# Output-projection phase: earlier loads of the w_out blocks, a new order for the second half of the products, and earlier preparation of the first FFN weights

A Trainium2 kernel in Tile, reviewed for correctness before it was run.

## The reference

~~~python
import jax, jax.numpy as jnp
from jax import lax
import numpy as np
D_MODEL = 1024
BATCH = 1
SEQ = 1024
DEPTH = 1
CHUNK = 64
LEFT_CHUNKS = 8
BAND = (LEFT_CHUNKS + 1) * CHUNK
ATT_HEADS = 8
ATT_HEAD_DIM = 64
ATT_WIDTH = ATT_HEADS * ATT_HEAD_DIM
MAX_REL_DIST = 128
SGU_CHUNK = 128
SGU_GROUPS = 4
SGU_WIDTH = 512
SGU_GROUP_DIM = SGU_WIDTH // SGU_GROUPS
N_BRANCHES = 2
IN_WIDTH = 3 * ATT_WIDTH + 2 * SGU_WIDTH + N_BRANCHES * D_MODEL
D_FF = -(-(8 * D_MODEL) // (3 * 256)) * 256
EPS = 1e-6
kernel_name = "hybrid_chunk_attn_sgu_block"
def rmsnorm(x, g):
    xf = x.astype(jnp.float32)
    xf = xf * lax.rsqrt(jnp.mean(xf * xf, axis=-1, keepdims=True) + EPS)
    return (xf * g.astype(jnp.float32)).astype(x.dtype)
def layernorm(x, g, b):
    xf = x.astype(jnp.float32)
    mu = jnp.mean(xf, axis=-1, keepdims=True)
    var = jnp.mean(jnp.square(xf - mu), axis=-1, keepdims=True)
    y = (xf - mu) * lax.rsqrt(var + EPS) * g.astype(jnp.float32) + b.astype(jnp.float32)
    return y.astype(x.dtype)
def chunked_rel_attention(q, k, v, rel_bias):
    B, S, H, Dh = q.shape
    nc = S // CHUNK
    pad = LEFT_CHUNKS * CHUNK
    qc = q.reshape(B, nc, CHUNK, H, Dh)
    kp = jnp.pad(k, ((0, 0), (pad, 0), (0, 0), (0, 0)))
    vp = jnp.pad(v, ((0, 0), (pad, 0), (0, 0), (0, 0)))
    band_idx = jnp.arange(nc)[:, None] * CHUNK + jnp.arange(BAND)[None, :]
    kb = kp[:, band_idx]
    vb = vp[:, band_idx]
    scores = jnp.einsum('bcqhd,bckhd->bhcqk', qc, kb).astype(jnp.float32) * (Dh ** -0.5)
    q_pos = pad + jnp.arange(CHUNK)
    k_pos = jnp.arange(BAND)
    rel = jnp.clip(q_pos[:, None] - k_pos[None, :], -MAX_REL_DIST, MAX_REL_DIST) + MAX_REL_DIST
    bias = rel_bias.astype(jnp.float32)[:, rel]
    scores = scores + bias[None, :, None, :, :]
    key_chunk = jnp.arange(nc)[:, None] - LEFT_CHUNKS + (k_pos // CHUNK)[None, :]
    valid = key_chunk >= 0
    scores = jnp.where(valid[None, None, :, None, :], scores, jnp.float32(-1e30))
    probs = jax.nn.softmax(scores, axis=-1).astype(v.dtype)
    out = jnp.einsum('bhcqk,bckhd->bcqhd', probs, vb)
    return out.reshape(B, S, H * Dh)
def spatial_gating(u, v, ln_g, ln_b, w_s, b_s):
    B, S, _ = v.shape
    ng = S // SGU_CHUNK
    v = layernorm(v, ln_g, ln_b)
    vg = v.reshape(B, ng, SGU_CHUNK, SGU_GROUPS, SGU_GROUP_DIM)
    causal = jnp.tril(jnp.ones((SGU_CHUNK, SGU_CHUNK), dtype=bool))
    w = jnp.where(causal[None], w_s, jnp.zeros_like(w_s))
    mixed = jnp.einsum('gts,bnsgd->bntgd', w, vg) + b_s.T[None, None, :, :, None]
    return u * mixed.reshape(B, S, SGU_WIDTH)
def setup_inputs(seed: int = 0) -> dict:
    key = jax.random.key(seed)
    ks = jax.random.split(key, 16)
    f32 = jnp.float32
    def nrm(k, shape, scale):
        return jax.random.normal(k, shape, f32) * scale
    x = nrm(ks[0], (BATCH, SEQ, D_MODEL), 1.0)
    norm_mix = 1.0 + nrm(ks[1], (DEPTH, D_MODEL), 0.02)
    w_in = nrm(ks[2], (DEPTH, D_MODEL, IN_WIDTH), D_MODEL ** -0.5)
    att_rel_bias = nrm(ks[3], (DEPTH, ATT_HEADS, 2 * MAX_REL_DIST + 1), 0.1)
    sgu_norm_gain = 1.0 + nrm(ks[4], (DEPTH, SGU_WIDTH), 0.02)
    sgu_norm_bias = nrm(ks[5], (DEPTH, SGU_WIDTH), 0.02)
    sgu_w = nrm(ks[6], (DEPTH, SGU_GROUPS, SGU_CHUNK, SGU_CHUNK), 0.5 * SGU_CHUNK ** -0.5)
    sgu_b = 1.0 + nrm(ks[7], (DEPTH, SGU_GROUPS, SGU_CHUNK), 0.02)
    w_br_att = nrm(ks[8], (DEPTH, ATT_WIDTH, D_MODEL), ATT_WIDTH ** -0.5)
    w_br_sgu = nrm(ks[9], (DEPTH, SGU_WIDTH, D_MODEL), SGU_WIDTH ** -0.5)
    b_gate = nrm(ks[10], (DEPTH, N_BRANCHES, D_MODEL), 0.02)
    w_out = nrm(ks[11], (DEPTH, D_MODEL, D_MODEL), D_MODEL ** -0.5)
    norm_ffn = 1.0 + nrm(ks[12], (DEPTH, D_MODEL), 0.02)
    w_ffn_in = nrm(ks[13], (DEPTH, D_MODEL, 2 * D_FF), D_MODEL ** -0.5)
    w_ffn_out = nrm(ks[14], (DEPTH, D_FF, D_MODEL), D_FF ** -0.5)
    norm_final = 1.0 + nrm(ks[15], (D_MODEL,), 0.02)
    return {"x": x, "norm_mix": norm_mix, "w_in": w_in, "att_rel_bias": att_rel_bias,
            "sgu_norm_gain": sgu_norm_gain, "sgu_norm_bias": sgu_norm_bias,
            "sgu_w": sgu_w, "sgu_b": sgu_b, "w_br_att": w_br_att, "w_br_sgu": w_br_sgu,
            "b_gate": b_gate, "w_out": w_out, "norm_ffn": norm_ffn,
            "w_ffn_in": w_ffn_in, "w_ffn_out": w_ffn_out, "norm_final": norm_final}
def reference(x, norm_mix, w_in, att_rel_bias, sgu_norm_gain, sgu_norm_bias, sgu_w, sgu_b,
              w_br_att, w_br_sgu, b_gate, w_out, norm_ffn, w_ffn_in, w_ffn_out, norm_final):
    B, S, D = x.shape
    h = x
    for l in range(DEPTH):
        xn = rmsnorm(h, norm_mix[l])
        proj = xn @ w_in[l]
        q, k, v, u, vs, gate_logits = jnp.split(
            proj, np.cumsum([ATT_WIDTH, ATT_WIDTH, ATT_WIDTH, SGU_WIDTH, SGU_WIDTH]).tolist(), axis=-1)
        q = q.reshape(B, S, ATT_HEADS, ATT_HEAD_DIM)
        k = k.reshape(B, S, ATT_HEADS, ATT_HEAD_DIM)
        v = v.reshape(B, S, ATT_HEADS, ATT_HEAD_DIM)
        att = chunked_rel_attention(q, k, v, att_rel_bias[l])
        sgu = spatial_gating(jax.nn.gelu(u), jax.nn.gelu(vs), sgu_norm_gain[l], sgu_norm_bias[l],
                             sgu_w[l], sgu_b[l])
        br_att = att @ w_br_att[l]
        br_sgu = sgu @ w_br_sgu[l]
        gates = jax.nn.sigmoid(gate_logits.reshape(B, S, N_BRANCHES, D) + b_gate[l])
        merged = gates[:, :, 0] * br_att + gates[:, :, 1] * br_sgu
        h = h + merged @ w_out[l]
        hn = rmsnorm(h, norm_ffn[l])
        g, up = jnp.split(hn @ w_ffn_in[l], 2, axis=-1)
        h = h + (jax.nn.silu(g) * up) @ w_ffn_out[l]
    return rmsnorm(h, norm_final)
_first_inputs = setup_inputs
def setup_inputs(seed=0):
    import zlib
    import numpy as np
    out = dict(_first_inputs(seed))
    spreads = {}
    factors = {'norm_mix': 5.586,
     'att_rel_bias': 22.663,
     'sgu_norm_gain': 62.274,
     'sgu_norm_bias': 56.36,
     'sgu_b': 23.324,
     'b_gate': 8.0,
     'norm_ffn': 17.117,
     'norm_final': 8.203}
    for name, (base, spread) in spreads.items():
        noise = np.random.default_rng([zlib.crc32(name.encode()), seed]).standard_normal(out[name].shape)
        drawn = base * np.exp(spread * noise) if base else spread * noise
        out[name] = __import__('jax').numpy.asarray(drawn.astype(out[name].dtype))
    for name, factor in factors.items():
        out[name] = (out[name] * factor).astype(out[name].dtype)
    return out
_narrow_inputs = setup_inputs
def setup_inputs(seed=0):
    out = dict(_narrow_inputs(seed))
    wider = {'att_rel_bias': 4.12,
     'sgu_norm_gain': 3.64,
     'sgu_norm_bias': 3.61,
     'sgu_b': 3.26,
     'norm_final': 3.22}
    for name, times in wider.items():
        mean = out[name].mean()
        out[name] = (mean + times * (out[name] - mean)).astype(out[name].dtype)
    return out
_drawn_inputs = setup_inputs
def setup_inputs(seed=0):
    import zlib
    import numpy as np
    out = dict(_drawn_inputs(seed))
    spreads = {}
    factors = {}
    for name, (base, spread) in spreads.items():
        noise = np.random.default_rng([zlib.crc32(name.encode()), seed]).standard_normal(out[name].shape)
        drawn = base * np.exp(spread * noise) if base else spread * noise
        out[name] = __import__('jax').numpy.asarray(drawn.astype(out[name].dtype))
    for name, factor in factors.items():
        out[name] = (out[name] * factor).astype(out[name].dtype)
    return out
~~~

## The kernel before

This version passed the check below.

Parts that the change does not touch are left out, as marked.

~~~python
from contextlib import ExitStack
from itertools import chain
import numpy as np
import concourse.bass as bass
import concourse.tile as tile
from concourse import mybir
from concourse._compat import with_exitstack
from concourse.masks import make_identity
F32 = mybir.dt.float32
F32R = mybir.dt.float32r
AF = mybir.ActivationFunctionType
OP = mybir.AluOpType
P = 128
D = 1024
S = 1024
KB = D // P
HALF = 512
NT = S // P
HEADS = 8
DH = 64
PAIRS = HEADS // 2
BANDT = 5
GROUPS = 4
DFF = 2816
FB = DFF // P
PARTS = 3
LAST = FB - 6 * PARTS
TAKE_F = (0, 0, 1, 1, 1, 1, 1, 1, 1, 1)
TAKE_G = (0, 2, 1, 1, 1, 3, 2, 2, 2, 2, 2, 1, 1, 1, 1, 1, 1, 2, 1, 1, 2, 0, 3)
VECTOR_LO = "1247"
MAKE_FROM = 32
MADE, AHEAD = 4, 6
LOW_G = ((0, 1, 1, 1, 0, 1, 0, 1, 1, 1, 0, 1, 0, 1, 1, 1, 0, 1, 0, 1, 1), (1, 0, 0, 0, 0, 1, 1, 0, 1, 0, 0, 1, 0, 0, 1, 0, 1, 1, 0, 0, 1))
SHARES = (((4, 5), (4, 4)), ((4, 3), (4, 4)), ((4, 3), (6, 4)), ((4, 4), (3, 3)))
WAKE = 18
SUM_AT, SPREAD_AT = 12, 8
EPS = 1e-6
NEG = -1e30
GELU_A = 0.044715
GELU_C = 0.7978845608028654
@with_exitstack
def encoder_block(ctx: ExitStack, tc: tile.TileContext, xT, w_in, w_v, w_vs, w_att, w_sgu, w_out,
                  w_ffn_in, w_ffn_out, rel, sgu_wT, sgu_rows, sgu_b, vecs, out):
    nc = tc.nc
    PSUM = bass.MemoryType.PSUM
    const = ctx.enter_context(tc.tile_pool(name="const", bufs=1))
    slots = ctx.enter_context(tc.tile_pool(name="slots", bufs=36))
    wpool = ctx.enter_context(tc.tile_pool(name="wpool", bufs=2))
    tmps = ctx.enter_context(tc.tile_pool(name="tmps", bufs=4))
    small = ctx.enter_context(tc.tile_pool(name="small", bufs=4))
    dram = ctx.enter_context(tc.tile_pool(name="dram", bufs=1, space=bass.MemoryType.DRAM))
    mixer = ctx.enter_context(ExitStack())
    more = mixer.enter_context(tc.tile_pool(name="more", bufs=4))
    ps_d = ctx.enter_context(tc.tile_pool(name="ps_d", bufs=2, space=PSUM))
    banks = ctx.enter_context(ExitStack())
    ps_w = banks.enter_context(tc.tile_pool(name="ps_w", bufs=1, space=PSUM))
    ctx.enter_context(tc.manual_schedule())
    def slot(name, shape=(P, S), dt=F32, pool=slots):
        return pool.tile(list(shape), dt, name=name, tag="slot")
    def tmp(name):
        return tmps.tile([P, HALF], F32, name=name, tag="tmp")
    halves = (slice(0, HALF), slice(HALF, S))
    psum = {"wide": ps_w, "dense": [(ps_d, "dense", 2)], "n": 0}
    def dense_ps(name):
# ... lines 65 to 67 left out
        return pool.tile([P, HALF], F32, name=name, tag=tag, bufs=bufs)
    def wide_ps(name, tag, shape=(P, S)):
        if psum["wide"] is None:
            return dense_ps(name)
        return psum["wide"].tile(list(shape), F32, name=name, tag=tag, bufs=1 + (tag == "v"))
# ... lines 73 to 82 left out
    def weight_parts(name, pool=wpool):
        return [pool.tile([P, D], F32R, name=f"{name}_{part}", tag=part) for part in ("hi", "lo")]
    def dma_to(n):
        while state["dma"] < min(n, len(units)):
            u = units[state["dma"]]
            u["raw"] = wpool.tile([P, u["cols"]], F32, name=u["name"] + "_raw", tag="raw")
            nc.sync.dma_start(u["raw"], u["src"])
            state["dma"] += 1
    def split_unit(step):
# ... lines 92 to 95 left out
        for a in range(0, u["cols"], step):
            hi, lo, raw = (u[part][:, a:min(a + step, u["cols"])] for part in ("hi", "lo", "raw"))
            nc.scalar.copy(hi, raw)
            yield 1
            (u["lo_engine"] or nc.gpsimd).tensor_tensor(out=lo, in0=raw, in1=hi.bitcast(F32), op=OP.subtract)
            yield 1
        state["split"] += 1
# ... lines 103 to 189 left out
    vec = const.tile([P, 40], F32, name="vec")
    nc.sync.dma_start(vec, vecs)
    g_mix, g_ffn, g_fin, b_gate = vec[:, 0:8], vec[:, 8:16], vec[:, 16:24], vec[:, 24:40]
    ident = const.tile([P, P], F32, name="ident")
    make_identity(nc, ident)
    ones = const.tile([P, 1], F32, name="ones")
    nc.gpsimd.memset(ones, 1.0)
    minus_half = const.tile([P, NT], F32, name="minus_half")
    nc.gpsimd.memset(minus_half, -0.5)
    def inverse_rms(name, ss, n):
        a = small.tile([P, n], F32, name=name + "_a", tag="rms_a")
        y = small.tile([P, n], F32, name=name + "_y", tag="rms_y")
        t = small.tile([P, n], F32, name=name + "_t", tag="rms_t")
# ... lines 203 to 238 left out
    def load_first(c0, c1):
        s = slice(c0 * P, c1 * P)
        for u in (qw[0], kw[0]):
            if c0 == 0:
                for part in ("raw", "hi", "lo"):
                    u[part] = wpool.tile([P, D], F32 if part == "raw" else F32R, name=u["name"] + part, tag=part)
            nc.sync.dma_start(u["raw"][:, s], u["src"][:, s])
        yield 1
        for u in (qw[0], kw[0]):
            hi, lo, raw = (u[part][:, s] for part in ("hi", "lo", "raw"))
            nc.scalar.copy(hi, raw)
            nc.gpsimd.tensor_tensor(out=lo, in0=raw, in1=hi.bitcast(F32), op=OP.subtract)
    awake = wide_ps("awake", "s")[:, :P]
    warm = small.tile([P, 1], F32, name="warm", tag="warm", bufs=1)
    nc.scalar.activation(warm, ones, AF.Square)
    POOL_SQUARES = (2, 3)
# ... lines 255 to 293 left out
    rstd_tok = const.tile([P, NT], F32, name="rstd_tok")
# ... lines 295 to 353 left out
    def load_bias(h):
        b = apool.tile([P, band], F32, name=f"bias{h}", tag="bias", bufs=3)
# ... lines 356 to 364 left out
    def scores(i):
# ... lines 366 to 380 left out
        p = apool.tile([P, band], F32, name=f"p{i}", tag="p")
        low, tot, inv = (small.tile([P, 1], F32, name=f"{n}{i}", tag=n) for n in ("low", "tot", "inv"))
# ... lines 383 to 394 left out
    def turn(i):
# ... lines 396 to 401 left out
        if t % 2 == 0:
            pairs[h] = apool.tile([P, 2, band], F32R, name=f"pth{i}", tag="pth")
        hi = pairs[h][:, t % 2]
        lo = apool.tile([P, band], F32R, name=f"ptl{i}", tag="ptl")
# ... lines 406 to 442 left out
    def put_values(i):
# ... lines 444 to 449 left out
        low = apool.tile([P, 2 * P], F32, name=f"low{i}", tag="low", bufs=1)[:DH]
# ... lines 451 to 496 left out
    with tc.tile_pool(name="apool", bufs=2) as apool:
# ... lines 498 to 547 left out
    late = mixer.enter_context(tc.tile_pool(name="late", bufs=6))
# ... lines 549 to 555 left out
    def gate_values():
# ... lines 557 to 561 left out
        agg = small.tile([P, NT, 2], F32, name="agg", tag="agg", bufs=1)
        scale = small.tile([P, NT], F32, name="lnr", tag="lnr", bufs=1)
        rest = {}
        def gelu_end(t):
            y = vh[t // 2][:, t % 2]
            drain(rest.pop(t)(y))
            stats = small.tile([P, 6], F32, name=f"stats{t}", tag="stats")
            nc.vector.bn_stats(stats, y)
            nc.vector.bn_aggr(agg[:, t], stats)
        def deviations(t0, n):
            a, s = (small.tile([P, n], F32, name=f"ln{x}{t0}", tag=f"ln{x}") for x in "as")
# ... lines 573 to 659 left out
    def gate_operands():
        raw, tiles = [], None
        for k in range(KB):
            raw.append(slot(f"xn{k}", pool=late if k < 6 else more))
            nc.sync.dma_start(raw[k], xT[k * P:(k + 1) * P, :])
        def norm(k, s):
            last = k == KB - 1
            dst = tmp("xn7")[:, :] if last and s == halves[1] else raw[k][:, s]
            nc.vector.scalar_tensor_tensor(dst, raw[k][:, s], g_mix[:, k:k + 1], rstd[:, s], op0=OP.mult, op1=OP.mult)
            return dst
        xn.append(norm(0, slice(0, S)))
# ... lines 671 to 710 left out
            yield 1
        for k in range(4):
            tiles[k] = [slot(f"t4b22{x}{k}", (P, 2, HALF), F32R, pool=more if k == 3 else late) for x in "hl"]
            put_m("b22", k, at(4 + k, 1), tiles[k], 1)
            yield 1
            put_m("t4", k, at(4 + k, 0), tiles[k], 0)
            yield 1
        put_low(low_m)
    for half, s in enumerate(halves):
        gate_of_first(0, s)
    ending = iter(())
    for j in range(KB):
        if j == 1:
            for n, _ in enumerate(dense(gw[1], xg, early_gate(1))):
                if n % 12 == 11:
                    split_to(units.index(vsw[n // 12]) + 1)
        for n, _ in enumerate(dense(bw[0, j], attT, branch_evac(0, j))):
            if n % 4 == 3:
                next(ending, 0)
        if j == 1:
            ending = gate_values()
            next(ending)
        for g in {4: (0,), 5: (1,), 6: (2, 3)}.get(j, ()):
            mix_positions(g)
            if g == GROUPS - 1:
                ending = gate_operands()
    banks.close()
    ps_f = ctx.enter_context(tc.tile_pool(name="ps_f", bufs=6, space=PSUM))
    psum.update(wide=None, dense=[(ps_f, "dense", 6)] * 6 + [(ps_d, "dense", 2)] * 2, n=-1)
    order_m = [(p[0], int(p[1])) for p in "11 12 21 61 51 71 22 41 31 62 13 52 72 23 42 32 63 53 73 33 43".split()]
    order_m += [(p, j) for j in range(4, KB) for p in "1625734"]
    moving = {"1": "b11", "2": "b21", "3": "b22", "4": "t4", "5": "t1", "6": "t2", "7": "t3"}
    bank_of = {"1": ("c1", True), "2": ("c1", False), "5": ("c3", True), "3": ("c3", False),
               "6": ("c2", True), "7": ("c2", False), "4": ("c2", False)}
    raws_m, parts_m, state_m = {}, {}, {"next": 0}
    live_m = {j: {} for j in range(1, KB)}
    def load_gate(b, j, half=None):
        if j < KB:
            src = w_in[12 + KB * b + j]
            if b:
                raws_m[b, j, half] = places[:, half]
                nc.sync.dma_start(raws_m[b, j, half], src[:, halves[half]])
            else:
                t = wpool.tile([P, D], F32, name=f"wg{b}_{j}", tag="raw")
                nc.sync.dma_start(t, src)
                raws_m[b, j, 0], raws_m[b, j, 1] = (t[:, s] for s in halves)
    def prepare_m(n):
        while state_m["next"] < min(n, len(order_m)):
            i = state_m["next"]
            p, j = order_m[i]
            if i % 2 == 0:
                parts_m[i // 2] = weight_parts(f"wm{i}")
            a11, a12, a21, a22 = (raws_m.get((b, j, half)) for b in range(2) for half in range(2))
            def combine(dst, op, x, y):
                nc.vector.tensor_tensor(out=dst, in0=x, in1=y, op=op)
                return dst
            if p == "6":
                live_m[j]["s3"] = combine(late.tile([P, HALF], F32, name=f"s3_{j}", tag="s3", bufs=1), OP.subtract, a11, a21)
                combine(a21, OP.add, a21, a22)
                src = combine(a11, OP.subtract, a21, a11)
            elif p == "3":
                src = combine(a12, OP.subtract, a12, a11)
            else:
                src = {"1": a11, "2": a12, "4": a22, "5": a21, "7": live_m.get(j, {}).get("s3")}[p]
            c = slice(i % 2 * HALF, (i % 2 + 1) * HALF)
            split([x[:, c] for x in parts_m[i // 2]], src, nc.vector if p in "67" else None)
            if p == "3":
                load_gate(0, j + 2)
            elif p in "54":
                load_gate(1, j + 1, int(p == "4"))
            state_m["next"] += 1
    def product_m(i):
        p, j = order_m[i]
        e = live_m[j]
        name, first = (f"p{p}", True) if p in "12" else bank_of[p]
        if first:
            e[name] = dense_ps(f"m{name}_{j}")
        multiply(e[name], [x[:, i % 2 * HALF:(i % 2 + 1) * HALF] for x in parts_m[i // 2]], right_m[moving[p]], first)
    def collect_m(i):
        p, j = order_m[i]
        e = live_m[j]
        def gate(b, x, src):
            nc.scalar.activation(x, src, AF.Sigmoid, bias=b_gate[:, KB * b + j:KB * b + j + 1])
        def op(engine, out, x, y, op):
            engine.tensor_tensor(out=out, in0=x, in1=y, op=op)
        vector, pool = nc.vector, nc.gpsimd if j < KB - 1 else nc.vector
        def whole():
            js = {2: (0, 1), 3: (2, 3), 5: (4, 5), 6: (6,), 7: (7,)}.get(j, ())
            if js:
                yield 1
                yield from split_merged(0, js)
                yield 1
                yield from split_merged(1, js)
        if p == "1":
            e["s"] = of_branch(1, j - 1, 0) if j < 3 else late.tile([P, HALF], F32, name=f"p1_{j}", tag="p1", bufs=1)
            nc.scalar.copy(e["s"], e["p1"])
        elif p == "2":
            x = tmp(f"ga{j}")
            op(vector, x, e["p2"], e["s"], OP.add)
            yield 1
            gate(0, x, x)
            yield 1
            op(nc.gpsimd, of_branch(0, 0, j), x, of_branch(0, 0, j), OP.mult)
        elif p == "6":
            e["g"] = tmp(f"gb{j}")
            op(vector, e["g"], e["c2"], e["s"], OP.add)
        elif p == "5":
            e["m"] = tmp(f"gd{j}")
            op(vector, e["m"], e["c3"], e["s"], OP.add)
        elif p == "7":
            x = e["m"]
            op(vector, x, e["c2"], x, OP.add)
            yield 1
            gate(1, x, x)
            yield 1
            op(vector, x, x, of_branch(1, 1, j), OP.mult)
        elif p == "3":
            x = e["g"]
            op(vector, x, e["c3"], x, OP.add)
            yield 1
            gate(0, x, x)
            yield 1
            op(pool, x, x, of_branch(0, 1, j), OP.mult)
            yield 1
            op(vector, of_branch(0, 1, j), x, e["m"], OP.add)
        elif p == "4":
            x = tmp(f"gc{j}")
            op(vector, x, e["c2"], e["s"], OP.add)
            yield 1
            gate(1, x, x)
            yield 1
            op(vector, x, x, of_branch(1, 0, j), OP.mult)
            op(vector, of_branch(0, 0, j), x, of_branch(0, 0, j), OP.add)
            yield from whole()
    for j in range(KB):
        for n, _ in enumerate(dense(bw[1, j], sgu, branch_evac(1, j))):
            if n % 6 == 5:
                next(ending, 0)
        if j == KB - 2:
            places = slot("places", (P, 2, HALF), pool=more)
            load_gate(0, 1)
            load_gate(0, 2)
            load_gate(1, 1, 0)
            load_gate(1, 1, 1)
            prepare_m(2)
    raws_w, parts_w = {}, {}
    def load_w(j):
        raws_w[j] = slot(f"wo{j}") if j == 1 else wpool.tile([P, D], F32, name=f"wo{j}", tag="raw")
        nc.sync.dma_start(raws_w[j], w_out[j])
    def split_w(j):
        hi, lo = two_slots(f"wo_{j}") if j in (0, 3, 4, 5) else weight_parts(f"wo_{j}", fpool if j > 5 else wpool)
        parts_w[j] = dict(hi=hi, lo=lo)
        for n, s in enumerate(halves):
            if j < 2:
                split((hi[:, s], lo[:, s]), raws_w[j][:, s], nc.vector if n else None)
            else:
                split_later((hi[:, s], lo[:, s]), raws_w[j][:, s])
    late_w = []
    def later(n, *op):
        late_w.extend(op)
        while len(late_w) > n:
            out, x, y, kind = late_w.pop(0)
            nc.vector.tensor_tensor(out=out, in0=x, in1=y, op=kind)
    def split_later(dst, src):
        hi, lo = dst
        nc.scalar.copy(hi, src)
        later(2, (lo, src, hi.bitcast(F32), OP.subtract))
    drain(ending)
    ending = other_operands_m()
    for i, (p, j) in enumerate(order_m):
        prepare_m(i + 3 + (i == 0))
        if (p, j) == ("2", KB - 1):
            load_w(0)
            load_w(1)
        if (p, j) == ("3", KB - 1):
            split_w(0)
        if (p, j) == ("4", KB - 1):
            load_w(2)
            split_w(1)
        product_m(i)
        for g in pending[:]:
            if next(g, 0) == 0:
                pending.remove(g)
        g = collect_m(i)
        if next(g, 0):
            pending.append(g)
        take(ending, (4, 3, 3, 3, 2, 2)[i] if i < 6 else 0)
    while pending:
        for g in pending[:]:
            if next(g, 0) == 0:
                pending.remove(g)
    mixer.close()
    ffn = ctx.enter_context(ExitStack())
    fpool = ffn.enter_context(tc.tile_pool(name="fpool", bufs=2))
    def ftmp(name):
        return fpool.tile([P, HALF], F32, name=name, tag="ftmp", bufs=6)
    h = []
    h_dram = dram.tile([KB, P, S], F32, name="h_dram")
    act_dram = dram.tile([FB, P, S], F32, name="act_dram")
    def add_squares(acc, x, first, engine):
        if first:
            nc.scalar.activation(acc, x, AF.Square)
            return
        q = tmp("sq")[:, :x.shape[1]]
        nc.scalar.activation(q, x, AF.Square)
        engine.tensor_tensor(out=acc, in0=acc, in1=q, op=OP.add)
    def residual(j):
        if j < KB:
            h.append(slot(f"h{j}"))
            nc.sync.dma_start(h[j], xT[j * P:(j + 1) * P, :])
    def operand(name):
        return [[slot(f"{name}{part}{i}", (P, 2, HALF), F32R) for i in range(2)] for part in "hl"]
    def put(name, k, src, lo_engine):
        split([x[k // 2][:, k % 2] for x in right[name]], src, lo_engine)
    right = {}
    exact = [slot(f"exact{i}", (P, 2, HALF)) for i in range(KB // 2)]
    def normed(k, s, bc, dst):
        nc.vector.scalar_tensor_tensor(dst, h[k][:, s], g_ffn[:, k:k + 1], bc, op0=OP.mult, op1=OP.mult)
    order = [("1", 0)] + [x for f in range(1, AHEAD) for x in (("1", f), ("2", f - 1))] + [("2", AHEAD - 1)]
    for f in range(FB):
        order += [("5", f)] * (f == 0 or f >= AHEAD) + [("6", f), ("3", f), ("7", f)]
        if f + 1 < AHEAD:
            order += [("5", f + 1), ("4", f)]
        elif f + 1 < FB:
            order += [("1", f + 1), ("4", f), ("2", f + 1)]
        else:
            order += [("4", f)]
    raws, sums, parts, state_f, low_f = {}, {}, {}, {"next": 0}, []
    def load_raw(f, i):
        name = f"f{'gu'[i]}{f}"
        t = (wpool, fpool)[f % 2].tile([P, D], F32, name=name, tag="raw")
        nc.sync.dma_start(t, w_ffn_in[i * FB + f])
        raws.setdefault(f, []).append(t)
    def load_pair(f):
        if f < FB:
            load_raw(f, 0)
            load_raw(f, 1)
    def combine(name, op, x, y):
        t = fpool.tile([P, HALF], F32, name=name, tag="sum", bufs=3)
        nc.vector.tensor_tensor(out=t, in0=x, in1=y, op=op)
        return t
    def prepare_to(n):
        while state_f["next"] < min(n, len(order)):
            i = state_f["next"]
            p, f = order[i]
            if i % 2 == 0:
                parts[i // 2] = weight_parts(f"w{i}", (fpool, fpool, wpool, wpool)[i // 2 % 4])
            c = slice(i % 2 * HALF, (i % 2 + 1) * HALF)
            hi, lo = (x[:, c] for x in parts[i // 2])
            state_f["next"] += 1
            if f < MADE:
                while low_f:
                    put_low(low_f)
                for m, part in enumerate((hi, lo)):
                    nc.sync.dma_start(part.bitcast(F32), f_dram[f, int(p) - 1][:, halves[m]])
                continue
            (g0, g1), (u0, u1) = ((x[:, :HALF], x[:, HALF:]) for x in raws[f])
            if p == "5":
                src = sums["s1"] = combine(f"s1_{f}", OP.add, u0, u1)
            elif p == "6":
                src = sums["s2"] = combine(f"s2_{f}", OP.subtract, sums["s1"], g0)
            elif p == "3":
                src = combine(f"s4_{f}", OP.subtract, g1, sums["s2"])
            elif p == "7":
                src = combine(f"s3_{f}", OP.subtract, g0, u0)
            else:
                src = {"1": g0, "2": g1, "4": u1}[p]
            nc.scalar.copy(hi, src)
            while low_f:
                put_low(low_f)
            if p in VECTOR_LO and i < len(order) - 1:
                low_f.append((nc.vector, lo, src, hi.bitcast(F32)))
            else:
                nc.gpsimd.tensor_tensor(out=lo, in0=src, in1=hi.bitcast(F32), op=OP.subtract)
            if p == "4":
                load_pair(f + 2)
    acc = [ftmp("acc0"), ftmp("acc1")]
    def finish_row(j, half):
        x = h[j][:, halves[half]]
        if (j, half) in (order_w[0], order_w[KB]):
            nc.scalar.activation(acc[half], x, AF.Square)
        else:
            q = tmp("sq")
            nc.scalar.activation(q, x, AF.Square)
            later(2, (acc[half], acc[half], q, OP.add))
        if half:
            nc.sync.dma_start(h_dram[j], h[j])
    banks_w = {}
    def product_w(j, half, ks=range(KB)):
        if ks[0] == 0:
            banks_w[j, half] = dense_ps(f"wo{j}_{half}")
        for k in ks:
            for n, (w, x) in enumerate(passes(parts_w[j], k, merged[half][k])):
                nc.tensor.matmul(banks_w[j, half], w, x, start=k == 0 and n == 0, stop=k == KB - 1 and n == 2,
                                 skip_group_check=True)
    def collect_w(j, half):
        dst = h[j][:, halves[half]]
        nc.vector.tensor_tensor(out=dst, in0=dst, in1=banks_w.pop((j, half)), op=OP.add)
        finish_row(j, half)
    residual(0)
    load_w(3)
    def products_of(name, rows, width, put, sums):
        late_lo = []
        def finish_lo():
            for p, t, src in late_lo:
                nc.vector.tensor_tensor(out=t[:, width:2 * width], in0=src, in1=t[:, :width].bitcast(F32), op=OP.subtract)
                put(p, t[:, :2 * width].bitcast(F32))
            late_lo.clear()
        yield 1
        yield 1
        (a11, a12), (a21, a22) = ((t[:, :width], t[:, width:2 * width]) for t in rows)
        s1, s3 = sums()
        for p in "1725634":
            if p == "7":
                nc.vector.tensor_tensor(out=s3, in0=a11, in1=a21, op=OP.subtract)
            elif p == "5":
                nc.vector.tensor_tensor(out=s1, in0=a21, in1=a22, op=OP.add)
            elif p == "6":
                nc.vector.tensor_tensor(out=a11, in0=s1, in1=a11, op=OP.subtract)
            elif p == "3":
                nc.vector.tensor_tensor(out=a12, in0=a12, in1=a11, op=OP.subtract)
            src = {"1": a11, "2": a12, "4": a22, "5": s1, "6": a11, "7": s3, "3": a12}[p]
            t = slot(f"{name}_{p}", dt=F32R)
            nc.scalar.copy(t[:, :width], src)
            finish_lo()
            late_lo.append((p, t, src))
            yield 1
        finish_lo()
        yield 1
    rows_f = {}
    def load_rows_f(f):
        rows_f[f] = []
        for i in range(2):
            name = f"m{'gu'[i]}{f}"
            t = slot(name) if f % 2 else fpool.tile([P, D], F32, name=name, tag="raw")
            nc.sync.dma_start(t, w_ffn_in[i * FB + f])
            rows_f[f].append(t)
    load_rows_f(0)
    f_dram = dram.tile([MADE, 7, P, D], F32, name="f_dram")
    def weights_f():
        for f in range(MADE):
            yield from products_of(f"fw{f}", rows_f.pop(f), HALF,
                                   lambda p, t: nc.sync.dma_start(f_dram[f, int(p) - 1], t),
                                   lambda: [fpool.tile([P, HALF], F32, name=f"fws{n}_{f}", tag="sum", bufs=3)
                                            for n in range(2)])
    def first_operands(k):
        if k % 4 == 0:
            right[("b11", "b21")[k // 4]] = operand(("b11", "b21")[k // 4])
        blk = exact[k // 2][:, k % 2]
        normed(k, halves[0], bc, blk)
        split_later([x[k % 4 // 2][:, k % 2] for x in right[("b11", "b21")[k // 4]]], blk)
    order_w = [(j, 0) for j in range(KB)] + [(j, 1) for j in (6, 7, 0, 3, 4, 5, 1, 2)]
    making = weights_f()
    for i, (j, half) in enumerate(order_w):
        n = i - KB
        if 0 < i < 5:
            load_w(i + 3)
        if i < 6:
            split_w(i + 2)
        if i in (0, 4, 8):
            load_rows_f(i // 4 + 1)
        if i == 0:
            for m in range(2):
                product_w(m, 0, range(KB - 1))
        product_w(j, half, (KB - 1,) if i < 2 else range(KB))
        if i == 9:
            nc.scalar.activation(warm, ones, AF.Silu)
            load_pair(4)
        if n == 1:
            later(0)
            cols = inverse_rms("rms2_0", sum_features("ss2_0", acc[0], 4), 4)
        if n == 2:
            bc = dense_ps("bc2_0")
            spread(cols, bc, 4)
        if i:
            collect_w(*order_w[i - 1])
        for k in ((), (), (0, 1), (2,), (3, 4), (5, 6), (7,), ())[n] if n >= 0 else ():
            first_operands(k)
        take(making, 3 if i else 0)
        residual(i + 1)
        if n == 5:
            prepare_to(4)
    collect_w(*order_w[-1])
    later(0)
    drain(making)
    load_pair(5)
    live = {}
    def product(i):
        p, f = order[i]
        e = live.setdefault(f, {})
        name, first = bank_of[p]
        if first:
            e[name] = dense_ps(f"{name}_{f}")
        multiply(e[name], [x[:, i % 2 * HALF:(i % 2 + 1) * HALF] for x in parts[i // 2]],
                 [[x[k // 2][:, k % 2] for x in right[moving[p]]] for k in range(4)], first)
        if i % 2:
            del parts[i // 2]
    def store_act(f, half, x):
        nc.sync.dma_start(act_dram[f][:, halves[half]], x)
    def collect(i):
        p, f = order[i]
        e = live[f]
        if p == "1":
            if f < 2:
                e["sg"] = [ftmp(f"p1_{f}"), ftmp(f"g0_{f}")]
            else:
                t = slot(f"sg{f}", (P, 2, HALF))
                e["sg"] = [t[:, 0], t[:, 1]]
            nc.scalar.copy(e["sg"][0], e["c1"])
        elif p == "2":
            nc.scalar.activation(e["sg"][1], e["c1"], AF.Silu)
        elif p == "5":
            e["p15"] = ftmp(f"p15_{f}")
            nc.vector.tensor_tensor(out=e["p15"], in0=e["c3"], in1=e["sg"][0], op=OP.add)
        elif p == "6":
            e["g"] = tmp(f"g{f}")
            nc.vector.tensor_tensor(out=e["g"], in0=e["c2"], in1=e["sg"][0], op=OP.add)
        elif p == "3":
            nc.vector.tensor_tensor(out=e["g"], in0=e["c3"], in1=e["g"], op=OP.add)
            nc.scalar.activation(e["g"], e["g"], AF.Silu)
        elif p == "7":
            u = tmp(f"u1_{f}")
            nc.vector.tensor_tensor(out=u, in0=e["c2"], in1=e["p15"], op=OP.add)
            nc.vector.tensor_tensor(out=u, in0=u, in1=e["g"], op=OP.mult)
            store_act(f, 1, u)
        else:
            u = tmp(f"u0_{f}")
            nc.vector.tensor_tensor(out=u, in0=e["c2"], in1=e["sg"][0], op=OP.add)
            nc.vector.tensor_tensor(out=u, in0=u, in1=e["sg"][1], op=OP.mult)
            store_act(f, 0, u)
            del live[f]
    b12, t12, b22 = [], [], []
    def at(tiles, k):
        return tiles[k // 2][:, k % 2]
    def fill(tiles, name):
        tiles.extend(slot(f"{name}{i}", (P, 2, HALF)) for i in range(2))
    def other_operands(bc):
        low = []
        def put_later(name, k, src):
            hi, lo = (x[k // 2][:, k % 2] for x in right[name])
            nc.scalar.copy(hi, src)
            low.append((nc.vector, lo, src, hi.bitcast(F32)))
            if len(low) > 1:
                put_low(low)
        fill(b12, "b12")
        fill(t12, "t12")
        right["t1"] = operand("t1")
        for k in range(4):
            normed(k, halves[1], bc, at(b12, k))
            nc.vector.tensor_tensor(out=at(t12, k), in0=at(b12, k), in1=at(exact, k), op=OP.subtract)
            put_later("t1", k, at(t12, k))
            yield 1
        fill(b22, "b22f")
        right["t2"] = operand("t2")
        for k in range(4):
            normed(4 + k, halves[1], bc, at(b22, k))
            nc.vector.tensor_tensor(out=at(t12, k), in0=at(b22, k), in1=at(t12, k), op=OP.subtract)
            put_later("t2", k, at(t12, k))
            yield 1
        right["b22"] = operand("b22")
        for k in range(4):
            put_later("b22", k, at(b22, k))
            yield 1
        for name, tiles, x, y in (("t3", b12, b22, b12), ("t4", exact[2:], exact[2:], t12)):
            right[name] = operand(name)
            for k in range(4):
                nc.vector.tensor_tensor(out=at(tiles, k), in0=at(x, k), in1=at(y, k), op=OP.subtract)
                put_later(name, k, at(tiles, k))
                yield 1
        put_low(low)
    order_g = [(0, r, p) for p, r in (("1", 0), ("1", 1), ("1", 2), ("2", 0), ("1", 3), ("2", 1), ("2", 2), ("2", 3))]
    order_g += [(c, r, p) for c in range(PARTS) for r in range(4) for p in ("1652734" if c else "65734")]
    W3 = 3 * P
    g_dram = dram.tile([len(order_g), P, 2 * W3], F32, name="g_dram")
    def weights_g():
        for c in range(PARTS):
            for r in range(4):
                rows = [slot(f"fo{c}_{j}") for j in (2 * r, 2 * r + 1)]
                for t, j in zip(rows, (2 * r, 2 * r + 1)):
                    nc.sync.dma_start(t[:, :2 * W3], w_ffn_out[j][:, c * 2 * W3:(c + 1) * 2 * W3])
                def sums():
                    t = slot(f"gs{c}_{r}", (P, 2, HALF))
                    return t[:, 0, :W3], t[:, 1, :W3]
                yield from products_of(f"gw{c}_{r}", rows, W3,
                                       lambda p, t: nc.sync.dma_start(g_dram[order_g.index((c, r, p))], t), sums)
    others = iter(())
    making = weights_g()
    last_pair = order.index(("4", FB - 2))
    for i in range(last_pair - 5):
        prepare_to(i + 4)
        product(i)
        collect(i)
        if i == 0:
            cols = inverse_rms("rms2_1", sum_features("ss2_1", acc[1], 4), 4)
        if i == 2:
            bc = dense_ps("bc2_1")
            spread(cols, bc, 4)
            others = other_operands(bc)
        take(others, TAKE_F[i] if i < len(TAKE_F) else 2)
        if i >= MAKE_FROM:
            take(making, 1 + (i % 8 == 0))
    drain(making)
    fo = [block(f"fo{j}", w_ffn_out[j][:, PARTS * 6 * P:], LAST * P, keep=hi_lo_slot,
                lo_engine=nc.vector if j == 1 else None) for j in range(KB)]
    staged, right_g, act = {}, {}, {}
    def stage_act(f):
        staged[f] = slot(f"stage{f}")
        nc.sync.dma_start(staged[f], act_dram[f])
    def operands_g(c):
        low = []
        one, two = ([staged.pop(6 * c + 3 * i + k) for k in range(3)] for i in range(2))
        x = {n: [t[:, halves[h]] for t in ts] for n, ts, h in
             (("b11", one, 0), ("b12", one, 1), ("b21", two, 0), ("b22", two, 1))}
        x.update(t1=x["b11"], t2=x["b11"], t3=x["b12"], t4=x["b21"])
        sums = dict(t1=("b12", "b11"), t2=("b22", "t1"), t3=("b22", "b12"), t4=("b21", "t2"))
        n = 0
        for name in ("b11", "t1", "t2", "b21", "t3", "b22", "t4") if c else ("b11", "b21", "t1", "t2", "t3", "b22", "t4"):
            right_g[c, name] = []
            for k in range(3):
                src = x[name][k]
                if name in sums:
                    y, z = (x[m][k] for m in sums[name])
                    nc.vector.tensor_tensor(out=src, in0=y, in1=z, op=OP.subtract)
                hi, lo = hi_lo_slot(f"{name}_{c}_{k}")
                right_g[c, name].append((hi, lo))
                nc.scalar.copy(hi, src)
                low.append((nc.vector if LOW_G[min(c, 1)][n] else nc.gpsimd, lo, src, hi.bitcast(F32)))
                n += 1
                if len(low) > 1:
# ... lines 1240 to 1243 left out
    def prepare_g(n):
        while state_g["next"] < min(n, len(order_g)):
            i = state_g["next"]
            t = wpool.tile([P, D], F32R, name=f"g{i}", tag=("raw", "raw", "hi", "lo", "hi", "lo")[i % 6])
# ... lines 1248 to 1274 left out
    for i in range(last_pair - 5, len(order)):
# ... lines 1276 to 1278 left out
        if order[i] == ("5", FB - 1):
            coming = operands_g(0)
        prepare_to(i + 5)
        product(i)
        prepare_g({("5", FB - 1): 4, ("3", FB - 1): 6}.get(order[i], 2 if i > last_pair else 0))
# ... lines 1284 to 1288 left out
    gpool = ctx.enter_context(tc.tile_pool(name="gpool", bufs=1))
    h_all = gpool.tile([P, KB, S], F32, name="h_all", tag="h")
    h = [h_all[:, j] for j in range(KB)]
    first_g = gpool.tile([P, 4, HALF], F32, name="first_g", tag="first")
# ... lines 1293 to 1369 left out
def kernel(**inputs):
# ... lines 1371 to 1394 left out
    aps = {n[3:]: nc.dram_tensor(n, v.shape, mybir.dt.from_np(v.dtype), kind="ExternalInput").ap()
           for n, v in arrays.items()}
    out = nc.dram_tensor("out", (D, S), F32, kind="ExternalOutput").ap()
# ... lines 1398 to 1402 left out
~~~

## The change

The change brings the `w_out` blocks on chip sooner. Blocks 4 and 5 are loaded into the large `slot` pool before the loop, and blocks 6 and 7 follow as soon as `split_w` has consumed an earlier raw tile. The second-half products run in the order 6, 7, 0, 1, 2, 3, 4, 5, so the `wpool` weight parts of blocks 1 and 2 come free early. That lets `prepare_to` fetch seven prepared FFN weights before the FFN loop begins. The normalised first operands are spread more evenly over the last iterations.

~~~diff
--- before.py
+++ after.py
@@ -854,9 +854,9 @@
             load_gate(1, 1, 1)
             prepare_m(2)
     raws_w, parts_w = {}, {}
     def load_w(j):
-        raws_w[j] = slot(f"wo{j}") if j == 1 else wpool.tile([P, D], F32, name=f"wo{j}", tag="raw")
+        raws_w[j] = slot(f"wo{j}") if j in (1, 4, 5) else wpool.tile([P, D], F32, name=f"wo{j}", tag="raw")
         nc.sync.dma_start(raws_w[j], w_out[j])
     def split_w(j):
         hi, lo = two_slots(f"wo_{j}") if j in (0, 3, 4, 5) else weight_parts(f"wo_{j}", fpool if j > 5 else wpool)
         parts_w[j] = dict(hi=hi, lo=lo)
@@ -1006,10 +1006,12 @@
     def collect_w(j, half):
         dst = h[j][:, halves[half]]
         nc.vector.tensor_tensor(out=dst, in0=dst, in1=banks_w.pop((j, half)), op=OP.add)
         finish_row(j, half)
+    load_w(3)
     residual(0)
-    load_w(3)
+    load_w(4)
+    load_w(5)
     def products_of(name, rows, width, put, sums):
         late_lo = []
         def finish_lo():
             for p, t, src in late_lo:
@@ -1058,16 +1060,16 @@
             right[("b11", "b21")[k // 4]] = operand(("b11", "b21")[k // 4])
         blk = exact[k // 2][:, k % 2]
         normed(k, halves[0], bc, blk)
         split_later([x[k % 4 // 2][:, k % 2] for x in right[("b11", "b21")[k // 4]]], blk)
-    order_w = [(j, 0) for j in range(KB)] + [(j, 1) for j in (6, 7, 0, 3, 4, 5, 1, 2)]
+    order_w = [(j, 0) for j in range(KB)] + [(j, 1) for j in (6, 7, 0, 1, 2, 3, 4, 5)]
     making = weights_f()
     for i, (j, half) in enumerate(order_w):
         n = i - KB
-        if 0 < i < 5:
-            load_w(i + 3)
         if i < 6:
             split_w(i + 2)
+            if i < 2:
+                load_w(i + 6)
         if i in (0, 4, 8):
             load_rows_f(i // 4 + 1)
         if i == 0:
             for m in range(2):
@@ -1083,14 +1085,14 @@
             bc = dense_ps("bc2_0")
             spread(cols, bc, 4)
         if i:
             collect_w(*order_w[i - 1])
-        for k in ((), (), (0, 1), (2,), (3, 4), (5, 6), (7,), ())[n] if n >= 0 else ():
+        for k in ((), (), (0,), (1, 2), (3,), (4, 5), (6,), (7,))[n] if n >= 0 else ():
             first_operands(k)
         take(making, 3 if i else 0)
         residual(i + 1)
-        if n == 5:
-            prepare_to(4)
+        if n in (3, 5):
+            prepare_to(4 if n == 3 else 7)
     collect_w(*order_w[-1])
     later(0)
     drain(making)
     load_pair(5)
~~~

## The check

The check is the build for the chip, then a run in the instruction-level simulator with its race detector on. The run must end, and the outputs must be finite and agree with the reference within bounds. The ways it can end:

A. it passes
B. a data race: two accesses to the same memory (SBUF, PSUM or DRAM) that nothing orders, a PSUM bank conflict among them
C. a semaphore race: a wait that different increments can meet, or an increment or clear that is not ordered with a wait and can change what the wait sees
D. deadlock or hang: instructions wait on each other for ever, whether the build finds the cycle, the simulator stops, or the run times out
E. NaN or inf turns up in an output or on the way
F. wrong values: finite, but they differ from the reference by more than the check allows
G. a read of memory that was never written or still holds another tile's data, or an access out of bounds
H. the build refuses the kernel: no space, an operand or instruction that the hardware rules do not allow, or a check of the builder such as low-precision accumulation
I. the chip stops the program with an error

## The review, before the run

**`slot` capacity (36).** This count assumes eight slots for each half of `merged`, since `split_merged` is not shown.
- At i=3 the live tiles are merged 16, `wo_0/3/4/5` parts 8, rows_f1 2, h0..h3 4, raw wo5 1 and about two `fw` tiles, which makes 33.
- At i=6 the total is about 35, as before the change.
- At i=14 it is M1 8, `wo_5` 2, h 8, rows_f3 2, exact 4, b11 4, b21 4 and one or two `fw`, which makes 33 or 34.

Capacity holds.

**`f_dram` read after write.** Each f takes ten steps of `products_of`, and product index q is stored in step 10f+4+q.
- At n=3 (i=11), 33 steps are done. The latest store needed, ("1",2), is step 24.
- At n=5 (i=13), 39 steps are done. `prepare_to(7)` needs ("1",3) at step 34 and ("2",2) at step 26.

All stores are traced before the reads.

**Weight-part buffers.** `w0` and `w2` in `fpool` reuse `wo_6` and `wo_7`, last read at i=8 and 9. `w4` and `w6` in `wpool` reuse `wo_1` and `wo_2`, last read at i=11 and 12. Safe.

**PSUM.** `bc` now lives until n=7. Only five `dense_ps` calls follow it inside the loop, against eight banks. Safe.

**Numerics.** `order_w[KB]` is still (6,1), so `acc[1]` starts correctly and only its summation order changes. Every `w_out` block is loaded and split once. `first_operands(7)` and `later(0)` precede `product(0)`. Safe.

**`wpool` tag `raw`, two buffers.** wo3 follows wo0, wo6 must follow wo2, and wo7 must follow wo3. The low halves are deferred by `later(2, ...)`, so a raw tile is still to be read after its `split_w` returns.
- `load_w(6)` at i=0 waits for the two low ops of wo2, which are traced in `split_w(3)` at i=1. They write the `lo` tag of `wpool` and run on Vector with nothing pending from sync. This wait resolves.
- `load_w(7)` at i=1 is traced after `split_w(3)`. At that point `late_w` holds both low ops of wo3. `collect_w(0,0)` takes the direct `Square` branch and flushes nothing. The two ops emerge only in `split_w(4)` at i=2.

The second wait is the doubtful one. Between `load_w(7)` and those ops, `residual(2)` issues `nc.sync.dma_start(h[j], ...)`. That is the first write of h2, a tile of tag `slot`, and it stands behind `load_w(7)` on the sync queue. `split_w(3)` takes `two_slots`, so the low part of `wo_3` is also a `slot` tile. Its first write is the deferred Vector op at i=2, after h2 in code order.

Tiles of one tag are first written in code order, which gives this chain:
- the `wo7` load needs wo3's raw buffer;
- wo3 is released only after its low ops;
- the first low op needs its `slot` turn after h2;
- h2's DMA stands behind the `wo7` load.

With queues kept in program order by `tc.manual_schedule()`, this is a cycle, although free slots remain.

The old code avoided it. `load_w(5)` at i=2 also waited for wo3, but it came directly before `split_w(4)`, and h2's load was already ahead of it on sync. The old loads of 6 and 7 waited on low tiles that already had their slots.

The cycle would dissolve if the scheduler let h2's DMA pass the blocked load. No visible line grants that, and the manual schedule suggests the contrary. `load_w(i + 6)` at i=1 deserves the least trust.

Chances: A 39%, B 2%, C 1%, D 50%, E 1%, F 2%, G 2%, H 2%, I 1%.

Forecast: D

## The result

The version deadlocked.

~~~text
DeadlockException: Deadlock detected!
Tile wo7_5682 (needed by I-5683, InstDMACopy from kernel.py::859) is waiting for a slot of tag 'raw' of pool 'wpool' (bufs=2); all of that tag's slots are held by wo3_5604, wo6_5621.
If the tiles on a line above must be live at the same time, raise bufs= for their tag or give some of them another tag.
  line 1400, in kernel: with tile.TileContext(nc) as tc:
~~~

## The repair

A later version passed the same check. Against the failing version:

~~~diff
--- before.py
+++ after.py
@@ -1059,22 +1059,23 @@
         if k % 4 == 0:
             right[("b11", "b21")[k // 4]] = operand(("b11", "b21")[k // 4])
         blk = exact[k // 2][:, k % 2]
         normed(k, halves[0], bc, blk)
         split_later([x[k % 4 // 2][:, k % 2] for x in right[("b11", "b21")[k // 4]]], blk)
     order_w = [(j, 0) for j in range(KB)] + [(j, 1) for j in (6, 7, 0, 1, 2, 3, 4, 5)]
     making = weights_f()
     for i, (j, half) in enumerate(order_w):
         n = i - KB
+        if i in (1, 2):
+            later(0)
+            load_w(i + 5)
         if i < 6:
             split_w(i + 2)
-            if i < 2:
-                load_w(i + 6)
         if i in (0, 4, 8):
             load_rows_f(i // 4 + 1)
         if i == 0:
             for m in range(2):
                 product_w(m, 0, range(KB - 1))
         product_w(j, half, (KB - 1,) if i < 2 else range(KB))
         if i == 9:
             nc.scalar.activation(warm, ones, AF.Silu)
             load_pair(4)
~~~

## Why

The fault is the place of `load_w(i + 6)` at trip i=1, before the deferred readers of the buffer it needs have been written.

The raw tiles of `wpool` come in the order wo0, wo2, wo3, wo6, wo7, since wo1, wo4 and wo5 now use `slot`. With two buffers, wo6 takes over wo2's and wo7 takes over wo3's. From wo2 on, a raw tile is read by two `nc.scalar.copy(hi, src)` and by two Vector subtractions. `later(2, ...)` keeps the last two subtractions back.

The code order is:
- i=0: `split_w(2)` leaves wo2's two subtractions in `late_w`. `load_w(6)` follows, then `residual(1)`.
- i=1: `split_w(3)` pushes wo3's two subtractions, which releases wo2's. `load_w(7)` follows. `collect_w(0,0)` takes the direct `Square` branch, so nothing leaves `late_w`. `residual(2)` then issues h2's load into a `slot` tile.
- i=2: `split_w(4)` writes the high part of block 4, and its `later` calls release wo3's subtractions.

The holder wo3 is written first, then the waiter wo7, then h2, then the operations that end wo3's hold. The load of wo7 waits for wo3's subtractions. The first of them is also the first write of the low part of block 3, a tile from `two_slots`. If that tile carries the tag `slot`, its turn comes after h2. h2's load stands behind wo7's on the sync queue, which closes the cycle. The message gives the two visible ends: wo7 "is waiting for a slot of tag 'raw'", and the slots are held by wo3 and wo6.

Two other readings fit less well. If a load could never precede the operations that free its buffer, wo6 would have stuck first, because its load at i=0 precedes wo2's subtractions at i=1. The message shows wo6 holding a slot. Block 2's parts come from `weight_parts` in `wpool`, so its subtractions do not stand in the `slot` order. A full `slot` pool is also unlikely: the message lists no waiter for it, and the repair adds no buffer.

The earlier kernel reused wo3's buffer with `load_w(5)` at i=2, directly before `split_w(4)`. h2's load was already ahead of it on the queue. That version passed.

The repair runs `later(0)` and then `load_w(i + 5)` at i=1 and i=2, before `split_w`. At i=2 wo3's two subtractions are written after h2's load and before wo7's load, so every wait of this chain points backwards in code order. This removes the cycle and does not merely silence the check. wo7's load is still issued three trips before `split_w(7)` at i=5.

Deleting `if i < 2:` and `load_w(i + 6)` belongs to the same move. The part for i=1, which flushes wo2's subtractions and moves wo6, does not look needed for the reported stall, because wo6 already had its slot (not run without it). Moving only `load_w(7)` to i=2 before `split_w(4)` would copy the old pattern, and might suffice (not run).

The tool does not name h2 or block 3's low part, and the body of `two_slots` is left out. The middle of the cycle is therefore inferred from the visible lines, from wo6 succeeding and from the two passing versions.

## On a chip

The build stopped with the exception at the exit of the `tile.TileContext` block, so this version gives no program that could reach a chip. The reuse of wo3's buffer is a true dependence, but on the reading above the cycle is closed by the builder's order of first writes for one tag, so it is not a rule of the chip that was broken. If such a circle of waits were emitted it would hang, since the Trainium skill's page "Debugging Trainium Hangs" lists an unsatisfiable set of dependencies among the causes of hangs.

## The review in hindsight

The forecast was right, and the message matches it: wo7 is the waiter and wo3 one of the two holders. The deciding step was to follow the deferred operations past the return of `split_w`: "`collect_w(0,0)` takes the direct `Square` branch and flushes nothing. The two ops emerge only in `split_w(4)` at i=2." It then asked what the sync queue issues between the load and those operations, and found `residual(2)`.

The review also kept wo6 and wo7 apart and said of wo6 that "This wait resolves". The tool confirms this by listing wo6 among the holders. The comparison with the old `load_w(5)` explains why a load written just before the freeing operations had worked.

One step was stated more firmly than the visible code allows: "`split_w(3)` takes `two_slots`, so the low part of `wo_3` is also a `slot` tile." The body of `two_slots` is left out, so the tag was an inference from the name, and the run does not print it.

## What to carry to other kernels

When a load is moved earlier, find the last reader of the buffer it will reuse, and check where that reader is really written if a helper defers it. If the load comes before that reader, list what the same queue issues in between, and ask whether the reader's own output tile must wait its turn behind one of those writes. Helpers with a first-trip exception, such as `finish_row` here, deserve a count of their own, because the push that normally releases an entry of the list may be missing there. Flushing the deferred readers before the load that reuses their buffer removed the cycle here.
